# A change to a kernel

A Trainium2 kernel in Tile. Each change is traced through the code before it is run; then its result is given, and at the end why.

## The inputs

From the reference program:

~~~python
D_MODEL = 1024
BATCH = 1
SEQ = 512
DEPTH = 1
GRID_W = 64
CTX_LEN = 256
N_Q_HEADS = 8
N_KV_HEADS = 2
HEAD_DIM = 64
GROUP = N_Q_HEADS // N_KV_HEADS
ATTN_DIM = N_Q_HEADS * HEAD_DIM
KV_DIM = N_KV_HEADS * HEAD_DIM
CONV_DIM = D_MODEL - ATTN_DIM
MIX_DIM = ATTN_DIM + CONV_DIM
CONV_K = 3
OFF_K = ATTN_DIM
OFF_V = OFF_K + KV_DIM
OFF_B = OFF_V + KV_DIM
OFF_C = OFF_B + CONV_DIM
OFF_U = OFF_C + CONV_DIM
MIX_IN_DIM = OFF_U + CONV_DIM
D_FF = 2816
N_MOD = 9
ROPE_THETA = 10000.0
Q_BLOCK = 128
ATTN_SCALE = HEAD_DIM ** -0.5
EPS = 1e-6
CHUNK = 64
N_META = 16
DN_HEADS = 8
DN_DK = 128
DN_DV = 256
DN_CONV = 4
DN_QK = DN_HEADS * DN_DK
DN_V = DN_HEADS * DN_DV
SB_HEADS = 8
SB_DH = 128
SB_W = SB_HEADS * SB_DH
SB_BLOCK = 128
D_FF_2 = -(-8 * D_MODEL // (3 * 256)) * 256
PROJ_WIDTH = 2 * DN_QK + 2 * DN_V + 2 * DN_HEADS + 3 * SB_W + 2 * D_MODEL
RMS_EPS = 1e-6
L2_EPS = 1e-6
_drawn_inputs = setup_inputs
def setup_inputs(seed=0):
    out = dict(first_inputs(seed))
    for name, value in second_inputs(seed + 1).items():
        if name != "x":
            out[name + "_2"] = value
    return out
def setup_inputs(seed=0):
    import zlib
    import numpy as np
    out = dict(_drawn_inputs(seed))
    spreads = {}
    factors = {'norm_ffn1': 5.793,
     'q_norm': 8.0,
     'k_norm': 8.0,
     'attn_out_norm': 4.316,
     'conv_out_norm': 4.358,
     'norm_ffn2': 6.478,
     'norm_mix_gain_2': 4.062,
     'dn_out_norm_gain_2': 8.0,
     'sb_q_norm_gain_2': 27.492,
     'sb_k_norm_gain_2': 26.957,
     'norm_ffn_gain_2': 12.953}
    for name, (base, spread) in spreads.items():
        noise = np.random.default_rng([zlib.crc32(name.encode()), seed]).standard_normal(out[name].shape)
        drawn = base * np.exp(spread * noise) if base else spread * noise
        out[name] = __import__('jax').numpy.asarray(drawn.astype(out[name].dtype))
    for name, factor in factors.items():
        out[name] = (out[name] * factor).astype(out[name].dtype)
    return out
~~~

## The kernel

This version passes the check below. Parts that the changes do not touch are left out, as marked.

~~~python
from contextlib import ExitStack
import numpy as np
import concourse.bass as bass
import concourse.tile as tile
from concourse import mybir
F32 = mybir.dt.float32
F32R = mybir.dt.float32r
I32 = mybir.dt.int32
AF = mybir.ActivationFunctionType
ALU = mybir.AluOpType
AX = mybir.AxisListType
PSUM = bass.MemoryType.PSUM
P = 128
D = 1024
KD = 8
S = 512
C = 256
NM = 16
T = S + NM
# ... lines 20 to 38 left out
def consts():
# ... lines 40 to 54 left out
    pair = (i % 64) // 2
    cos = np.cos(ang)[:, pair].T.astype(np.float32)
    sin = np.sin(ang)[:, pair].T.astype(np.float32)
# ... lines 58 to 65 left out
def prepare(inp):
# ... lines 67 to 83 left out
    d = {
        "xt": np.ascontiguousarray(a["x"][0].T.reshape(KD, P, S)),
        "ctxt": np.ascontiguousarray(a["ctx"][0].T.reshape(KD, P, C)),
# ... lines 87 to 89 left out
        "wada": np.ascontiguousarray(a["w_ada"][0]),
# ... lines 91 to 95 left out
        "wbd": np.ascontiguousarray(a["w_branch_dn_2"][0].reshape(16, P, D)),
# ... lines 97 to 100 left out
INS = ["xt", "ctxt", "metat", "vec", "cst", "rope", "eye", "wada", "w1i", "w1o", "wmi", "wmo", "w2i", "w2o",
       "win", "wab", "wbd", "wbs", "wo", "w3i", "w3o"]
class K:
    def __init__(self, tc, d, dbg=None):
# ... lines 105 to 108 left out
        self.V, self.A, self.T = tc.nc.vector, tc.nc.scalar, tc.nc.tensor
# ... lines 110 to 121 left out
    def tt(self, out, a, b, op):
        return self.V.tensor_tensor(out=out, in0=a, in1=b, op=op)
    def stt(self, out, a, s, b, op0, op1):
        return self.V.scalar_tensor_tensor(out=out, in0=a, scalar=s, in1=b, op0=op0, op1=op1)
    def ts(self, out, a, s1, op0, s2=None, op1=None):
        if op1 is None:
            return self.V.tensor_scalar(out=out, in0=a, scalar1=s1, scalar2=None, op0=op0)
        return self.V.tensor_scalar(out=out, in0=a, scalar1=s1, scalar2=s2, op0=op0, op1=op1)
    def act(self, out, a, func, bias=0.0, scale=1.0, **kw):
        return self.A.activation(out=out, in_=a, func=func, bias=bias, scale=scale, **kw)
    def split(self, h, l, src):
        self.act(h, src, AF.Copy)
        self.tt(l, src, h.bitcast(F32), ALU.subtract)
    def wload(self, ap, n, pre=None):
        raw = self.perm.tile([P, 1024], F32, name="raw", tag="raw", bufs=3)
        if pre is not None:
            pre(raw)
        else:
            dst = raw[:, :n]
            if len(ap.shape) == 3 and ap.shape[1] * ap.shape[2] == n:
                dst = dst.rearrange("p (a b) -> p a b", b=ap.shape[2])
            self.nc.sync.dma_start(dst, ap)
        wh = self.perm.tile([P, 1024], F32R, name="wh", tag="wh", bufs=self.NW)
        wl = self.perm.tile([P, 1024], F32R, name="wl", tag="wl", bufs=self.NW)
        self.split(wh[:, :n], wl[:, :n], raw[:, :n])
        return wh, wl
    def run(self, jobs, bg=None, ahead=1):
        loaded = {}
        def load(i):
            if i < len(jobs) and i not in loaded:
                loaded[i] = [self.wload(*l) for l in jobs[i][0]]
        for i in range(len(jobs)):
            for j in range(i, i + ahead + 1):
                load(j)
            jobs[i][1](loaded.pop(i))
            if bg:
                bg(i)
    def mm3(self, out, w, y, start, stop):
        outs = out if isinstance(out, list) else [out]
        ys = y if isinstance(y, list) else [y]
        for i, (a, b) in enumerate(((0, 0), (0, 1), (1, 0))):
            for o, yy in zip(outs, ys):
                self.T.matmul(o, lhsT=w[a], rhs=yy[b], start=start and i == 0, stop=stop and i == 2)
    def gemm(self, outs, ws, nk, ys, k0=0, start=True, stop=True):
        for k in range(nk):
            wh, wl = ws[k // 8]
            c = (k % 8) * P
            self.mm3(outs, (wh[:, c:c + P], wl[:, c:c + P]), ys(k0 + k), start and k == 0, stop and k == nk - 1)
    def open_mm(self, bufs=2):
        self.es_mm.close()
        self.mmb = bufs
        self.pmm = self.es_mm.enter_context(self.tc.tile_pool(name="pmm", bufs=1, space=PSUM))
    def mmtile(self):
        return self.pmm.tile([P, 1024], F32, name="mm", tag="mm", bufs=self.mmb)
    def rsqrt(self, out, v, a):
        self.act(a, v, AF.Ln)
        self.act(out, a, AF.Exp, scale=-0.5)
        self.act(a, out, AF.Square)
        self.stt(v, v, -0.5, a, ALU.mult, ALU.mult)
        self.stt(out, v, 1.5, out, ALU.add, ALU.mult)
    def rsqrt_small(self, out, v, a, b):
        self.ts(a.bitcast(I32), v.bitcast(I32), 1, ALU.logical_shift_right)
        self.ts(out.bitcast(I32), a.bitcast(I32), -1.0, ALU.mult, float(0x5F3759DF), ALU.add)
        for _ in range(3):
            self.tt(a, out, out, ALU.mult)
            self.stt(b, v, -0.5, a, ALU.mult, ALU.mult)
            self.stt(out, b, 1.5, out, ALU.add, ALU.mult)
    def pin(self, after):
        with self.tc.issue_after(after.ins):
            return self.A.preload_act_table_set(NEXP)
    def sq_add(self, f, src, lo, hi, pool, scale=1.0):
        if f == 0:
            self.act(self.acc[:, lo:hi], src, AF.Square, scale=scale)
        else:
            q = pool.tile([P, hi - lo], F32, name="sq", tag=f"sq{hi - lo}", bufs=2)
            self.act(q, src, AF.Square, scale=scale)
            self.tt(self.acc[:, lo:hi], self.acc[:, lo:hi], q, ALU.add)
    def r_from_acc(self, r, spans, pool, bank, n=D):
        v = pool.tile([P, 770], F32, name="rv", tag="tg", bufs=1 if pool.name == "m1" else 2)
        a = pool.tile([P, 770], F32, name="ra", tag="tu", bufs=2)
        for i, (ca, cr, k) in enumerate(spans):
            ps = bank()
            self.T.matmul(ps[:, :k], lhsT=self.cs("ones"), rhs=self.acc[:, ca:ca + k], start=True, stop=True)
            self.ts(v[:, cr:cr + k], ps[:, :k], 1.0 / n, ALU.mult, EPS, ALU.add)
            o = slice(cr, cr + k)
            self.rsqrt(r[:, o], v[:, o], a[:, o])
    def make_y(self, k, src, gain, dh, dl):
        self.act(dh, src, AF.Copy, scale=gain)
        self.stt(dl, src, gain, dh.bitcast(F32), ALU.mult, ALU.subtract)
    def ffn(self, kind, w_in, w_out, groups, pool, fin, bg=None, early=None):
        A_, n = kind == "A", (768 if kind == "A" else 512)
        r = self.r
        hid = {}
        gu = {}
        def ys(k):
            y, z = self.yh[k], self.yl[k]
            if kind == "A":
                return [(y[:, :512], z[:, :512]), (self.ych[k], self.ycl[k])]
            if kind == "B":
                return [(y[:, :256], z[:, :256]), (y[:, 256:514], z[:, 256:514])]
# ... lines 222 to 231 stand in the diff
                self.V.tensor_copy(t[:, 512:514], ps[:, 768:770])
            else:
                self.tt(t[:, :512], ps[:, :512], r[:, :512], ALU.mult)
            return t
        parts = [(0, 0, 512, 512)] + ([(514, 512, 256, 513)] if A_ else [])
        def gate(f):
            def go(ws, ps=None):
# ... lines 239 to 245 stand in the diff
            return go
        def up(f, slot):
            def go(ws, ps=None):
# ... lines 249 to 255 stand in the diff
                for c, o, w, b in parts:
                    if kind == "C":
                        self.tt(t[:, c:c + w], t[:, c:c + w], g[:, c:c + w], ALU.mult)
                    else:
                        self.stt(t[:, c:c + w], t[:, c:c + w], t[:, b:b + 1], g[:, c:c + w], ALU.add, ALU.mult)
                    self.split(hh[:, o:o + w], hl[:, o:o + w], t[:, c:c + w])
                hid[f] = (hh, hl)
            return go
        def out(grp, f, last):
            def go(ws):
                ps = self.mmtile()
                pieces = lambda k: [(hid[grp[k]][0][:, o:o + w], hid[grp[k]][1][:, o:o + w]) for _, o, w, _ in parts]
                self.gemm([ps[:, o:o + w] for _, o, w, _ in parts], ws, len(grp), pieces)
                fin(f, ps, last)
            return go
        jobs = []
        for gi, grp in enumerate(groups):
            for i, f in enumerate(grp):
                jobs.append(([(w_in[f], 1024)], gate(f)))
                jobs.append(([(w_in[NF + f], 1024)], up(f, i)))
            for f in range(KD):
                jobs.append(([(w_out[f, :, grp[0]:grp[-1] + 1, :], len(grp) * P)], out(grp, f, gi == len(groups) - 1)))
        if early:
            early(jobs[0][1], jobs[1][1])
            jobs = jobs[2:]
        self.run(jobs, bg)
    def ada_dma(self, raw, m, k):
# ... lines 283 to 298 stand in the diff
        row = pool.tile([P, 1024], F32, name="row", tag="araw", bufs=2)
        self.act(row[:4, :512], ps[0][:4], AF.Copy)
        self.V.tensor_copy(row[:4, 512:], ps[1][:4])
        tp = psum.tile([P, 512], F32, name="sb", tag="b1", bufs=2)
        t = tp[:, :32].rearrange("p (f c) -> p f c", c=4)
        for f in range(KD):
            self.T.transpose(t[:, f, :], row[:4, f * P:(f + 1) * P], self.cs("ident")[:4, :4])
        for i, dst in enumerate((self.mx, self.mc)):
            self.ada_out(m, dst[:, m, :], t[:, :, i])
            self.tt(dst[:, m, :], dst[:, m, :], t[:, :, 2 + i], ALU.add)
    def ada_dve(self, m, pool, psum):
        n = 2 if m < 5 else 1
        acc = [pool.tile([P, 1024], F32, name="aacc", tag=f"aacc{i}", bufs=1) for i in range(n)]
        for k in range(KD):
            raw = pool.tile([P, 1024], F32, name="araw", tag="araw", bufs=2)
            self.ada_dma(raw, m, k)
            for i in range(n):
                c = self.csil[:, k, i:i + 1]
                if k == 0:
                    self.ts(acc[i], raw, c, ALU.mult)
                else:
                    self.stt(acc[i], raw, c, acc[i], ALU.mult, ALU.add)
            yield
        for i in range(n):
            dst = (self.mx, self.mc)[i]
            t = pool.tile([P, 1024], F32, name="atr", tag="araw", bufs=2)
            self.V.transpose(t, acc[i])
            rd = pool.tile([P, 32], F32, name="ard", tag="ard", bufs=2)
            self.V.tensor_reduce(out=rd, in_=t.rearrange("p (b j) -> p b j", j=32), axis=AX.X, op=ALU.add)
            ps = psum.tile([P, 512], F32, name="aps", tag="b0", bufs=2)
            self.T.matmul(ps[:, :32], lhsT=self.sel, rhs=rd, start=True, stop=True)
            for q in range(4):
                sl = slice(32 * q, 32 * q + 32)
                self.tt(dst[sl, m, :], ps[sl, :32].rearrange("p (t q) -> p t q", q=4)[:, :, q],
                        self.vec("b_ada", m * 8, 8)[sl], ALU.add)
            yield
    def ffn1(self):
        tc, nc = self.tc, self.nc
        with ExitStack() as es:
            pool = es.enter_context(tc.tile_pool(name="f1", bufs=1, side="left", reuse_waits="tile"))
            psum = es.enter_context(tc.tile_pool(name="pf1", bufs=1, space=PSUM))
            self.ctx = [pool.tile([P, C], F32, name="ctx", tag=f"ctx{k}") for k in range(KD)]
            cs = pool.tile([P, 16], F32, name="cs")
            nc.sync.dma_start(self.vect, self.d["vec"])
            nc.sync.dma_start(self.cst[:, :P], self.d["cst"][:, :P])
            self.csil = pool.tile([P, 8, 2], F32, name="csil")
            cc = self.vec("c", 0, 16)
            self.pre = self.pin(self.act(cs, cc, AF.Silu))
            self.V.tensor_copy(self.csil, cs.rearrange("p (c k) -> p k c", c=2))
            self.csr4 = pool.tile([P, 8, 4], F32R, name="csr4")
            self.split(self.csr4[:, :, :2], self.csr4[:, :, 2:], self.csil)
            def slots(k):
                wh = self.perm.tile([P, 1024], F32R, name="wh", tag="wh", bufs=self.NW)
                wl = self.perm.tile([P, 1024], F32R, name="wl", tag="wl", bufs=self.NW)
                return [(wh[:, h * 512:(h + 1) * 512], wl[:, h * 512:(h + 1) * 512]) for h in range(2)]
            def spare(k):
                i = 4 + 2 * (k % 2)
                return [tuple(pool.tile([P, 768], F32R, name=q, tag=f"{q}{i + h}")[:, :512] for q in ("hh", "hl")) for h in range(2)]
            def after_last(ap):
                last = self.last_load
                def dma(raw):
                    with tc.issue_after(last.ins):
                        nc.sync.dma_start(raw, ap)
                return dma
            nc.vector.memset(self.r[:, 512:514], 1.0)
            for _ in self.ada_pe(1, pool, psum, slots):
                pass
            w = [None, None]
            w[0] = self.wload(None, 1024, after_last(self.d["w1i"][0]))
            with tc.issue_after(self.last_load.ins):
                for k in range(KD):
                    nc.sync.dma_start(self.x[k], self.d["xt"][k])
                    nc.sync.dma_start(self.ctx[k], self.d["ctxt"][k])
            w[1] = self.wload(None, 1024, after_last(self.d["w1i"][NF]))
            ga = pool.tile([P, 2, 8], F32, name="ga")
            self.stt(ga[:, 0], self.mx[:, 1, :], 1.0, self.vec("norm_ffn1", 0, 8), ALU.add, ALU.mult)
            self.stt(ga[:, 1], self.mc[:, 1, :], 1.0, self.vec("norm_ffn1", 0, 8), ALU.add, ALU.mult)
            for k in range(KD):
                self.make_y(k, self.x[k], ga[:, 0, k:k + 1], self.yh[k][:, :512], self.yl[k][:, :512])
                self.make_y(k, self.ctx[k], ga[:, 1, k:k + 1], self.ych[k][:, 2:], self.ycl[k][:, 2:])
            nc.sync.dma_start(self.cst[:, P:], self.d["cst"][:, P:NPERM])
            def early(gate, up):
# ... lines 381 to 411 stand in the diff
                nc.sync.dma_start(self.sel, self.d["cst"][:, NPERM + P:])
            g2 = pool.tile([P, 2, 8], F32, name="g2")
            g4 = pool.tile([P, 2, 8], F32, name="g4")
            def rest():
                for m in range(2, 9):
                    yield from self.ada_dve(m, pool, psum)
                    if m == 2:
                        self.ts(g2[:, 0], self.mx[:, 2, :], 0.5, ALU.mult)
                        self.ts(g2[:, 1], self.mc[:, 2, :], 0.5, ALU.mult)
                    if m == 4:
                        for i, mm in enumerate((self.mx, self.mc)):
# ... lines 423 to 429 stand in the diff
                self.stt(self.ctx[f], ps[:, 512:768], g2[:, 1, f:f + 1], self.ctx[f], ALU.mult, ALU.add)
                if last:
                    self.dump("x1", f, self.x[f])
                    self.dump("c1", f, self.ctx[f])
                    self.make_y(f, self.x[f], g4[:, 0, f:f + 1], self.yh[f][:, :512], self.yl[f][:, :512])
                    self.make_y(f, self.ctx[f], g4[:, 1, f:f + 1], self.ych[f][:, 2:], self.ycl[f][:, 2:])
                    for i, m in ((0, self.mx), (1, self.mc)):
                        self.split(self.ych[f][:, i:i + 1], self.ycl[f][:, i:i + 1], m[:, 3, f:f + 1])
                        self.V.tensor_copy(self.yh[f][:, 512:514], self.ych[f][:, 0:2].bitcast(F32))
                        self.V.tensor_copy(self.yl[f][:, 512:514], self.ycl[f][:, 0:2].bitcast(F32))
                    self.sq_add(f, self.x[f], 0, 512, pool)
                    self.sq_add(f, self.ctx[f], 512, 768, pool)
            self.ffn("A", self.d["w1i"], self.d["w1o"], [list(range(0, 8)), list(range(8, 15)), list(range(15, 22))],
                     pool, fin, bg, early)
            for _ in gen:
                pass
    def mixer1(self, yc):
        tc, nc = self.tc, self.nc
        r = self.r
        W = self.d["wmi"]
        with ExitStack() as es:
            pool = es.enter_context(tc.tile_pool(name="m1", bufs=1, side="left", reuse_waits="tile"))
            es_p = es.enter_context(ExitStack())
            psum = es_p.enter_context(tc.tile_pool(name="pm1", bufs=1, space=PSUM))
            tg = "s"
            rope = pool.tile([P, 2 * S], F32, name="rope")
            nc.sync.dma_start(rope, self.d["rope"])
            cos, sin = rope[:, :S], rope[:, S:]
            blk = pool.tile([P, P], F32, name="blk")
            nc.sync.dma_start(blk, self.d["cst"][:, NPERM:NPERM + P])
            bank = lambda: psum.tile([P, 512], F32, name=tg, tag=tg, bufs=2)
            self.r_from_acc(r, [(0, 0, 512), (512, 514, 256)], pool, bank)
            nc.vector.memset(r[:, 512:514], 1.0)
            ksh = [pool.tile([P, S + C], F32R, name="ksh", tag=f"ksh{g}") for g in range(2)]
            ksl = [pool.tile([P, S + C], F32R, name="ksl", tag=f"ksl{g}") for g in range(2)]
            qs = [pool.tile([P, S], F32R, name="qs", tag=f"qs{h}") for h in range(8)]
            vs = pool.tile([P, 6, 2, P], F32R, name="vs")
            at = [pool.tile([P, S], F32, name="at", tag=f"at{j}") for j in range(4)]
            tv = pool.tile([P, 770], F32, name="tv")
            sct = [cos, sin, tv[:, :S], pool.tile([P, S], F32, name="sct")]
            v2 = lambda q: q.rearrange("p (a b) -> p a b", a=2)
            def ysA(k):
                return [(self.yh[k][:, :512], self.yl[k][:, :512]), (self.ych[k], self.ycl[k])]
            def ysB(k):
                y, z = self.yh[k], self.yl[k]
                return [(y[:, :256], z[:, :256]), (y[:, 256:514], z[:, 256:514])]
            def kv_in(ws):
                ps = self.mmtile()
                self.gemm([ps[:, :512], ps[:, 512:770]], ws, KD, ysA)
                t = pool.tile([P, 770], F32, name="tg", tag="tg", bufs=1)
                self.tt(t, ps[:, :770], r, ALU.mult)
                o = pool.tile([P, 768], F32, name="ko", tag="to", bufs=2)
                self.act(o[:, :512], t[:, :512], AF.Identity, bias=t[:, 512:513])
                self.act(o[:, 512:], t[:, 514:], AF.Identity, bias=t[:, 513:514])
                return o
            def x_in(ws, out):
                ps = self.mmtile()
                self.gemm([ps[:, :256], ps[:, 512:770]], ws, KD, ysB)
                t = pool.tile([P, 770], F32, name="tg", tag="tg", bufs=1)
                self.V.tensor_copy(t[:, 512:513], ps[:, 768:769])
                self.tt(v2(t[:, :512]), v2(ps)[:, :, :256], v2(r[:, :512]), ALU.mult)
                self.act(out, t[:, :512], AF.Identity, bias=t[:, 512:513])
            def head_norm(o, n, gain):
                q = pool.tile([P, 770], F32, name="tu", tag="tu", bufs=2)
                self.act(q[:, :n], o, AF.Square)
                v = tv
                for c in range(0, n, 512):
                    w = min(512, n - c)
                    ps = bank()
                    self.T.matmul(ps[:, :w], lhsT=blk, rhs=q[:, c:c + w], start=True, stop=True)
                    self.ts(v[:, c:c + w], ps[:, :w], 1.0 / 64, ALU.mult, EPS, ALU.add)
                a = pool.tile([P, 770], F32, name="tu", tag="tu", bufs=2)
                self.rsqrt(q[:, :n], v[:, :n], a[:, :n])
                self.stt(o, o, gain, q[:, :n], ALU.mult, ALU.mult)
            def apply_rope(o):
                q = pool.tile([P, 770], F32, name="tu", tag="tu", bufs=2)[:, :512]
                self.V.stream_shuffle(q, o, [i ^ 1 for i in range(32)])
                self.tt(q, q, sin, ALU.mult)
                self.tt(o, o, cos, ALU.mult)
                self.tt(o, o, q, ALU.add)
            def job_k(ws):
# ... lines 511 to 513 left out
                for g in range(2):
                    a, b = slice(64 * g, 64 * g + 64), slice(64 - 64 * g, 128 - 64 * g)
                    for dst in (a, b):
                        self.act(ksh[g][dst], o[a], AF.Copy)
                    for dst in (a, b):
                        self.tt(ksl[g][dst], o[a], ksh[g][a].bitcast(F32), ALU.subtract)
            def job_v(ws):
                o = kv_in(ws)
                for c0, n in ((0, 4), (4, 2)):
                    ps = psum.tile([P, 512], F32, name="pt", tag="t", bufs=2)
                    for c in range(n):
                        self.T.transpose(ps[:, c * P:(c + 1) * P], o[:, (c0 + c) * P:(c0 + c + 1) * P], self.cs("ident"))
                    src = ps[:, :n * P].rearrange("p (c g d) -> p c g d", c=n, g=2)
                    for g in range(2):
                        self.split(vs[:, c0:c0 + n, g, 0:64], vs[:, c0:c0 + n, g, 64:128], src[:, :, g, :])
            def job_q(j):
                def go(ws):
# ... lines 531 to 534 left out
                    for e in range(2):
                        a, b = slice(64 * e, 64 * e + 64), slice(64 - 64 * e, 128 - 64 * e)
                        t = qs[2 * j + e]
                        self.act(t[a], o[a], AF.Copy)
# ... lines 539 to 546 left out
            psum = es_p.enter_context(tc.tile_pool(name="pm2", bufs=1, space=PSUM))
            tg, ns2 = "t", 1
            p2 = es.enter_context(tc.tile_pool(name="m2", bufs=1, side="right", reuse_waits="tile"))
            def unit(h, half):
                g, e, j = h // 4, h % 2, h // 2
                pr = []
                for qt in range(2):
                    q0 = (half * 2 + qt) * P
                    lq = qs[h][:, q0:q0 + P]
                    sx = psum.tile([P, 1024], F32, name="sx", tag="s2", bufs=ns2)
# ... lines 557 to 560 left out
                    self.V.tensor_reduce(out=st[:, 0:1], in_=sx[:, :768], axis=AX.X, op=ALU.max)
# ... lines 562 to 564 left out
                    self.V.reciprocal(st[:, 6:7], st[:, 3:4])
                    self.act(pt, pt, AF.Copy, scale=st[:, 6:7])
# ... lines 567 to 569 left out
                for c in range(3):
                    ps = psum.tile([P, 512], F32, name="pt", tag="t", bufs=2)
# ... lines 572 to 577 left out
                    self.split(h_, l_, ps)
                    pp.append((h_, l_))
                yield
                ps = psum.tile([P, 512], F32, name="pt", tag="t", bufs=2)
# ... lines 582 to 586 left out
                self.act(tmp[:64], ps[64:, :256], AF.Copy)
# ... lines 588 to 608 left out
            def job_in(nm, j):
                def go(ws):
                    t = p2.tile([P, 514], F32, name=nm, tag=nm, bufs=1) if nm != "cc" else pool.tile([P, 768], F32, name=nm, tag="to", bufs=2)
                    if nm == "cu":
# ... lines 613 to 622 left out
                    elif nm == "cc":
# ... lines 624 to 636 left out
            def normed(src, gain, dst):
                rr = pool.tile([P, 770], F32, name="to", tag="to", bufs=2)
                self.r_from_acc(rr, [(0, 0, 512)], pool, bank, n=512)
                for j in range(4):
                    t = pool.tile([P, 770], F32, name="tu", tag="tu", bufs=2)[:, :512]
                    self.stt(t, src[j], self.vec(gain, j), rr[:, :512], ALU.mult, ALU.mult)
                    self.split(*dst[j], t)
# ... lines 644 to 646 left out
            def job_out(ops, f, last):
                def go(ws):
# ... lines 649 to 651 left out
                    if last:
                        t = pool.tile([P, 770], F32, name="tu", tag="tu", bufs=2)[:, :512]
                        self.tt(t, ps[:, :512], ra[:, :512], ALU.mult)
                    self.stt(self.x[f], t, self.mx[:, 5, f:f + 1], self.x[f], ALU.mult, ALU.add)
                    if last:
                        self.dump("x2", f, self.x[f])
                        self.make_y(f, self.x[f], g7[:, f:f + 1], self.yh[f][:, :512], self.yl[f][:, :512])
                        for i in range(2):
                            self.split(self.yh[f][:, 512 + i:513 + i], self.yl[f][:, 512 + i:513 + i], self.mx[:, 6, f:f + 1])
# ... lines 661 to 665 left out
            ra = pool.tile([P, 770], F32, name="to", tag="to", bufs=2)
            def finish(ws):
                for _ in gen:
                    pass
                self.r_from_acc(ra, [(512, 0, 512)], pool, bank, n=512)
# ... lines 671 to 674 left out
            self.r_from_acc(self.r, [(0, 0, 512)], pool, bank)
    def ffn2(self):
        tc, nc = self.tc, self.nc
        with ExitStack() as es:
# ... lines 679 to 695 left out
            self.act(ms, meta, AF.Square)
            self.sm = self.perm.tile([P, NM], F32, name="sm")
            self.V.tensor_reduce(out=self.sm, in_=ms.rearrange("p k t -> p t k"), axis=AX.X, op=ALU.add)
    def mixer2(self, upto):
        tc, nc, d = self.tc, self.nc, self.d
        es = ExitStack()
        with es:
# ... lines 703 to 714 left out
            p1 = es_1.enter_context(tc.tile_pool(name="p1", bufs=1, side="right", reuse_waits="tile"))
# ... lines 716 to 728 left out
            self.T.matmul(ps[:, :512], lhsT=self.cs("ones"), rhs=self.acc[:, :512], start=True, stop=True)
            self.T.matmul(ps[:, 512:], lhsT=self.cs("ones"), rhs=self.acc[:, 512:], start=True, stop=True)
            self.ts(v[:, NM:], ps[:, :512], 1.0 / D, ALU.mult, EPS, ALU.add)
            ps2 = q1.tile([P, 512], F32, name="z", tag="z", bufs=2)
            self.T.matmul(ps2[:, :NM], lhsT=self.cs("ones"), rhs=self.sm, start=True, stop=True)
            self.ts(v[:, :NM], ps2[:, :NM], 1.0 / D, ALU.mult, EPS, ALU.add)
# ... lines 735 to 737 left out
            self.act(a2[:, NM:], r1[:, NM:], AF.Square)
            self.tt(a2[:, NM:], ps[:, 512:], a2[:, NM:], ALU.mult)
            self.ts(a2[:, NM:], a2[:, NM:], 1.0 / D, ALU.mult, EPS, ALU.add)
# ... lines 741 to 743 left out
            self.V.tensor_copy(R[:, :NM], r1[:, :NM])
# ... lines 745 to 762 left out
            def pre_ab(raw):
                nc.vector.memset(raw, 0.0)
                nc.sync.dma_start(raw.rearrange("p (k c) -> p k c", c=P)[:, :, :16], d["wab"])
            def job_ab(ws):
# ... lines 767 to 774 left out
                self.V.tensor_copy(ab[:, :4], ps[:, :64].rearrange("p (c x) -> p c x", c=4))
                self.V.tensor_copy(ab[:16, 4], ps[:16, 64:80])
# ... lines 777 to 810 left out
            self.V.tensor_copy(col[:, :, :4], ps[:, :10].rearrange("p (a c) -> p a c", a=2)[:, :, :4])
            self.V.tensor_copy(col[:16, :, 4:], ps[:16, :10].rearrange("p (a c) -> p a c", a=2)[:, :, 4:])
# ... lines 813 to 815 left out
            def job_k(h):
                def go(ws):
                    ps = mT()
                    self.gemm([ps[:, :264], ps[:, 512:776]], ws, KD, ysT)
                    src = v2(ps)[:, :, :264]
                    hh = p1.tile([P, T], F32R, name="kh", tag="kh", bufs=2)
                    hl = p1.tile([P, T], F32R, name="kl", tag="kl", bufs=2)
                    self.split(v2(hh), v2(hl), src)
                    q = pu()
                    self.act(v2(q), src, AF.Square)
# ... lines 826 to 829 left out
                    w5 = lambda nm: p1.tile([P, 5], F32, name=nm, tag=nm, bufs=2)
                    nk, rk = w5("nk"), w5("rk")
                    self.V.tensor_copy(nk[:, 4:], col[:, 1, 4:])
# ... lines 833 to 835 left out
                    heads[h].update(k=(hh, hl), rk=rk)
                return go
            def job_q(h):
                def go(ws):
# ... lines 840 to 842 left out
                    self.act(t, ps[:, :512], AF.Copy)
                    self.act(q, t, AF.Square)
# ... lines 845 to 850 left out
                    hh = p1.tile([P, S], F32R, name="qh", tag="qh", bufs=2)
                    hl = p1.tile([P, S], F32R, name="ql", tag="ql", bufs=2)
                    self.split(hh, hl, t)
                    heads[h]["q"] = (hh, hl)
                return go
            def job_sv(h):
                def go(ws):
# ... lines 858 to 860 left out
                    self.act(v2(t), v2(ps)[:, :, :264], AF.Copy)
# ... lines 862 to 866 left out
                    self.split(vh[:, :4], vl[:, :4], ps.rearrange("p (c x) -> p c x", c=4))
                    ps = q1.tile([P, 512], F32, name="z", tag="z", bufs=2)
                    self.T.transpose(ps[:16, :P], t[:, 512:], self.cs("ident"))
                    self.split(vh[:16, 4], vl[:16, 4], ps[:16, :P])
# ... lines 871 to 873 left out
            def scr(nm, m, c0):
                i = turn[nm] = 1 - turn.get(nm, 1)
                return self.x[2 * ("sa", "ls", "lk", "xs").index(nm) + i][:m, c0:]
            def sb_head(h):
# ... lines 878 to 884 left out
                def first(j):
                    m, c0 = min(P, T - P * j), max(0, P * j - NM)
                    z = q1.tile([P, 512], F32, name="z", tag="z", bufs=2)[:m, c0:]
                    self.mm3(z, (kh[:, P * j:P * j + m], kl[:, P * j:P * j + m]), (qh[:, c0:], ql[:, c0:]), True, True)
                    xs, sa, ls, lk = scr("xs", m, c0), scr("sa", m, c0), scr("ls", m, c0), scr("lk", m, c0)
                    self.act(xs, z, AF.Copy, scale=rk[:m, j:j + 1])
# ... lines 891 to 898 left out
                    self.split(lkh, lkl, lk)
                    return m, c0, ls, lkh, lkl
                def second(j, m, c0, ls, lkh, lkl):
# ... lines 902 to 909 left out
                    wh = p1.tile([P, 512], F32R, name="wh", tag="wh", bufs=2)[:m, c0:]
                    wl = p1.tile([P, 512], F32R, name="wl", tag="wl", bufs=2)[:m, c0:]
                    rc = col[:m, 0, j:j + 1]
                    self.act(wh, ls, AF.Copy, scale=rc)
                    self.stt(wl, ls, rc, wh.bitcast(F32), ALU.mult, ALU.subtract)
                    for i, (a, b) in enumerate(((vh, wh), (vh, wl), (vl, wh))):
# ... lines 916 to 924 left out
                self.split(osb[h][0], osb[h][1], pv)
# ... lines 926 to 963 left out
            def job_gd(f):
                def go(ws):
# ... lines 966 to 971 left out
                    self.act(bd[f], t, AF.Copy)
# ... lines 973 to 985 left out
            for f in range(KD):
                self.split(mgh[f], mgl[f], ms[f])
# ... lines 988 to 997 left out
    def delta(self, es, eg, gl, kdl, beta, g5, bd, first, free, tail, last):
# ... lines 999 to 1006 left out
        def bank(tag="d"):
            return qd.tile([P, 512], F32, name=tag, tag=tag, bufs=2)
        def tile_(tag, n, bufs=1, dt=F32):
# ... lines 1010 to 1016 left out
        def conv(ws, wname, j, nj, out, c0):
# ... lines 1018 to 1023 left out
            self.act(u, t[:, c0:c0 + n], AF.Copy, scale=w(0))
# ... lines 1025 to 1052 left out
        def prep(h):
# ... lines 1054 to 1061 left out
            ps = bank()
            self.T.matmul(ps, lhsT=cs("ti"), rhs=G, start=True, stop=True)
            self.act(G, ps, AF.Exp)
            ps = bank()
# ... lines 1066 to 1070 left out
            self.act(u, kt, AF.Square)
            u2 = tile_("cu", T, 2)
            self.act(u2[:, :S], qt, AF.Square)
            ps = bank()
# ... lines 1075 to 1095 left out
            ps = bank()
# ... lines 1097 to 1102 left out
            ps = bank()
# ... lines 1104 to 1109 left out
            LD, X, tmp = self.acc, tile_("X", 256), tile_("xt", 256)
# ... lines 1111 to 1114 left out
            ps = bank()
            for c in range(4):
                self.T.matmul(ps[:, c * P:(c + 1) * P], lhsT=ch(kt, c), rhs=ch(qt, c, 0), start=True, stop=True)
            ps2 = bank()
# ... lines 1119 to 1123 left out
            ps, psm = bank(), bank()
# ... lines 1125 to 1128 left out
            for c in range(4):
                self.act(kd[:, c * P:(c + 1) * P], ps[:, c * P:(c + 1) * P], AF.Copy, scale=kdl[:, c, h:h + 1])
            self.act(kdm[:16], psm[:16, :P], AF.Copy, scale=kdl[:16, 4, h:h + 1])
# ... lines 1132 to 1143 left out
            self.V.tensor_copy(XQ[:68].rearrange("p (c i) -> p c i", i=32), X[:68].rearrange("p (i c) -> p c i", c=8))
# ... lines 1145 to 1155 left out
        def inverse(h):
# ... lines 1157 to 1162 left out
            ps = bank()
            for c in range(4):
                self.T.transpose(c_(ps, c), c_(XT, c), idn)
            self.act(X, ps, AF.Copy)
            self.tt(m3(M), m3(L), bc(cs("m5")), ALU.mult)
            ps = bank()
            for c in range(4):
                self.T.matmul(c_(ps, c), lhsT=c_(M, c), rhs=c_(XT, c), start=True, stop=True)
            self.act(t1, ps, AF.Copy)
            yield
            ps, ps2 = bank(), bank()
# ... lines 1174 to 1180 left out
            ps = bank()
            for c in range(4):
                self.T.matmul(c_(ps, c), lhsT=c_(M, c), rhs=c_(XT, c), start=True, stop=True)
            self.act(t1, ps, AF.Copy)
            ps = bank()
# ... lines 1186 to 1189 left out
        def values(h, half):
# ... lines 1191 to 1195 left out
            ps, psm = bank("e"), bank("e")
# ... lines 1197 to 1199 left out
            for c in range(4):
                self.act(vb[:, c * 256 + half * P:c * 256 + (half + 1) * P], ps[:, c * P:(c + 1) * P], AF.Copy, scale=co[:, c:c + 1])
            self.act(vbm[:16, half * P:(half + 1) * P], psm[:16, :P], AF.Copy, scale=co[:16, 4:5])
        def scan(h):
# ... lines 1204 to 1206 left out
            ps = bank("e")
            self.T.matmul(ps[:16, :256], lhsT=s["XTm"][:16, :16], rhs=s["vbm"][:16], start=True, stop=True)
            vn = tile_("vn", 256, 2)
            self.act(vn[:16], ps[:16, :256], AF.Copy)
            ps = bank("e")
            self.T.matmul(ps[:, :256], lhsT=s["kdm"][:16], rhs=vn[:16], start=True, stop=True)
            S0 = tile_("S", 256, 2)
            self.act(S0, ps[:, :256], AF.Copy)
# ... lines 1215 to 1217 left out
            for c in range(4):
                ps = bank("e")
# ... lines 1220 to 1224 left out
                self.act(oq, ps[:, 256:], AF.Copy, scale=co[:, 18 + c:19 + c])
                yield
                ps = bank("e")
                self.T.matmul(ps[:, :256], lhsT=ch(XT, c, 0), rhs=vi, start=True, stop=True)
                vn = tile_("vn", 256, 2)
                self.act(vn, ps[:, :256], AF.Copy)
                yield
                ps = bank("e")
# ... lines 1233 to 1240 left out
                sq = tile_("oq", 256, 2)
                self.act(sq, oc, AF.Square, accum_out=so[:, c:c + 1])
# ... lines 1243 to 1251 left out
        def gated(h):
            s = st[h]
            og = []
            for half in range(2):
                ps = bank("e")
# ... lines 1257 to 1262 left out
                self.split(gh, gl_, z)
                og.append((gh, gl_))
            s["og"] = og
        def job_b(h, part):
            def go(ws):
                (wh, wl), og = ws[0], st[h]["og"]
                for j in range(4):
                    f = 4 * part + j
                    ps = self.mmtile()
                    for i in range(2):
                        c = i * 512 + j * P
                        self.mm3([ps[:, :512]], (wh[:, c:c + P], wl[:, c:c + P]), [og[i]], i == 0, i == 1)
                    if h == 0:
                        self.act(bd[f], ps[:, :512], AF.Copy)
# ... lines 1277 to 1310 left out
    def ffn3(self):
        tc, nc = self.tc, self.nc
        with ExitStack() as es:
            pool = es.enter_context(tc.tile_pool(name="f3", bufs=1, side="left", reuse_waits="tile"))
            psum = es.enter_context(tc.tile_pool(name="pf3", bufs=1, space=PSUM))
            self.r_from_acc(self.r, [(0, 0, 512)], pool, lambda: psum.tile([P, 512], F32, name="sb"))
# ... lines 1317 to 1321 left out
    def body(self, upto=9):
        tc, nc = self.tc, self.nc
        with ExitStack() as es:
            perm = self.perm = es.enter_context(tc.tile_pool(name="perm", bufs=1, side="left", reuse_waits="tile"))
# ... lines 1326 to 1328 left out
            self.vect = perm.tile([P, NV], F32, name="vec")
            self.cst = perm.tile([P, NPERM], F32, name="cst")
            self.cstr = perm.tile([P, 2 * P], F32R, name="cstr")
            self.x = [perm.tile([P, S], F32, name=f"x{k}", tag=f"x{k}") for k in range(KD)]
            self.yh = [perm.tile([P, T], F32R, name=f"yh{k}", tag=f"yh{k}") for k in range(KD)]
            self.yl = [perm.tile([P, T], F32R, name=f"yl{k}", tag=f"yl{k}") for k in range(KD)]
            self.mx = perm.tile([P, 9, 8], F32, name="mx")
            self.mc = perm.tile([P, 5, 8], F32, name="mc")
            self.acc = perm.tile([P, 2 * S], F32, name="acc")
            self.r = perm.tile([P, 2 + S + C], F32, name="r")
            self.last_silu = None
            yc = es.enter_context(ExitStack())
            pyc = yc.enter_context(tc.tile_pool(name="yc", bufs=1, side="right", reuse_waits="tile"))
            self.ych = [pyc.tile([P, 2 + C], F32R, name=f"ych{k}", tag=f"ych{k}") for k in range(KD)]
            self.ycl = [pyc.tile([P, 2 + C], F32R, name=f"ycl{k}", tag=f"ycl{k}") for k in range(KD)]
# ... lines 1344 to 1360 left out
def kernel(**inputs):
# ... lines 1362 to 1371 left out
    return np.ascontiguousarray(res.reshape(D, S).T).reshape(1, S, D)
~~~

## The check

Each version is built for the chip and then run in the instruction-level simulator with its race detector on. The run must end, and the outputs must be finite and agree with the reference within bounds. A version can fail by a data race, a semaphore race, a deadlock, NaN or inf, wrong values, a read of memory that it has not written, or a refusal by the build. The simulator fills memory that was never written with NaN and refuses most reads of bytes that still belong to an earlier tile. Tile gives a tile its slot at its first write; tiles of one tag take their slots in the order in which the code first writes them, while other ready work may be reordered; a deadlock over slots is found when the kernel is built.

## Change 1, to the kernel above

~~~diff
--- before.py
+++ after.py
@@ -222,10 +222,15 @@
             return [(y[:, :512], z[:, :512])]
         def outs(ps):
             return {"A": [ps[:, :512], ps[:, 512:770]], "B": [ps[:, :256], ps[:, 512:770]], "C": [ps[:, :512]]}[kind]
-        def scaled(ps, nm):
+        def scaled(ps, nm, more=False):
             t = pool.tile([P, 770], F32, name=nm, tag=nm, bufs=2)
             if kind == "A":
+                if more:
+                    e = pool.tile([P, 2], F32, name="more", tag="more", bufs=2)
+                    self.V.tensor_copy(e, ps[:, 770:772])
                 self.tt(t, ps[:, :770], r, ALU.mult)
+                if more:
+                    self.tt(t[:, 512:514], t[:, 512:514], e, ALU.add)
             elif kind == "B":
                 v = lambda q: q.rearrange("p (a b) -> p a b", a=2)
                 self.tt(v(t[:, :512]), v(ps)[:, :, :256], v(r[:, :512]), ALU.mult)
@@ -239,7 +244,7 @@
                 if ps is None:
                     ps = self.mmtile()
                     self.gemm(outs(ps), ws, KD, ys)
-                t = scaled(ps, "tg")
+                t = scaled(ps, "tg", ws is None)
                 for c, o, w, b in parts:
                     self.last_silu = self.act(t[:, c:c + w], t[:, c:c + w], AF.Silu, bias=0.0 if kind == "C" else t[:, b:b + 1])
                 gu[f] = t
@@ -249,7 +254,7 @@
                 if ps is None:
                     ps = self.mmtile()
                     self.gemm(outs(ps), ws, KD, ys)
-                t = scaled(ps, "tu")
+                t = scaled(ps, "tu", ws is None)
                 g = gu.pop(f)
                 hh = pool.tile([P, n], F32R, name="hh", tag=f"hh{slot}")
                 hl = pool.tile([P, n], F32R, name="hl", tag=f"hl{slot}")
@@ -283,16 +288,25 @@
         return self.nc.sync.dma_start(raw, self.d["wada"][k * P:(k + 1) * P, m * D:(m + 1) * D])
     def ada_out(self, m, dst, src):
         self.tt(dst, src, self.vec("b_ada", m * 8, 8), ALU.add)
+    def ada_raw(self, m, k, pool):
+        src = self.d["wada"][k * P:(k + 1) * P, m * D:(m + 1) * D]
+        if m == 0 and k < 4:
+            raw = [pool.tile([P, 768], F32, name="hr", tag=f"{q}{k}")[:, :512] for q in ("hh", "hl")]
+            for h in range(2):
+                self.nc.sync.dma_start(raw[h], src[:, h * 512:(h + 1) * 512])
+            return raw
+        if m == 0 or k % 5 < 3:
+            raw = self.perm.tile([P, 1024], F32, name="raw", tag="raw", bufs=3)
+        else:
+            raw = pool.tile([P, 1024], F32, name="araw", tag="araw", bufs=2)
+        self.last_load = self.nc.sync.dma_start(raw, src)
+        return [raw[:, :512], raw[:, 512:]]
     def ada_pe(self, m, pool, psum, halves):
         ps = [psum.tile([P, 512], F32, name="ap", tag="b0", bufs=2) for _ in range(2)]
         for k in range(KD):
-            if k % 5 < 3:
-                raw = self.perm.tile([P, 1024], F32, name="raw", tag="raw", bufs=3)
-            else:
-                raw = pool.tile([P, 1024], F32, name="araw", tag="araw", bufs=2)
-            self.last_load = self.ada_dma(raw, m, k)
+            raws = self.ada_raw(m, k, pool)
             for h, (wh, wl) in enumerate(halves(k)):
-                self.split(wh, wl, raw[:, h * 512:(h + 1) * 512])
+                self.split(wh, wl, raws[h])
                 for i, w in enumerate((wh, wl)):
                     self.T.matmul(ps[h][:4], lhsT=self.csr4[:, k, :], rhs=w, start=k == 0 and i == 0, stop=k == KD - 1 and i == 1)
             yield
@@ -381,31 +395,37 @@
                 ys = lambda k: [(self.yh[k][:, :512], self.yl[k][:, :512]), (self.ych[k][:, 2:], self.ycl[k][:, 2:])]
                 ps = [self.mmtile(), self.mmtile()]
                 outs = [[p[:, :512], p[:, 514:770]] for p in ps]
+                two = lambda p: p[:, 508:1024].rearrange("p (a b) -> p a b", b=258)[:, :, 4:6]
                 gen = self.ada_pe(0, pool, psum, spare)
                 for k in range(KD):
                     self.mm3(outs[0], (w[0][0][:, k * P:(k + 1) * P], w[0][1][:, k * P:(k + 1) * P]), ys(k), k == 0, k == KD - 1)
                 for k in range(KD):
                     self.mm3(outs[1], (w[1][0][:, k * P:(k + 1) * P], w[1][1][:, k * P:(k + 1) * P]), ys(k), k == 0, k == KD - 1)
                     next(gen)
-                    q = self.acc if k == 0 else pool.tile([P, 770], F32, name="sq", tag="tg" if k % 2 else "tu", bufs=2)
-                    self.act(q[:, :512], self.x[k], AF.Square)
-                    self.act(q[:, 512:768], self.ctx[k], AF.Square)
-                    if k:
-                        nc.gpsimd.tensor_tensor(out=self.acc[:, :768], in0=self.acc[:, :768], in1=q[:, :768], op=ALU.add)
-                self.r_from_acc(self.r, [(0, 0, 512), (512, 514, 256)], pool, lambda: psum.tile([P, 512], F32, name="sb", tag="b1", bufs=2))
+                    for j in range(2 * k, min(2 * k + 2, KD)):
+                        q = self.acc if j == 0 else pool.tile([P, 770], F32, name="sq", tag="tg" if j % 2 else "tu", bufs=2)
+                        self.act(q[:, :512], self.x[j], AF.Square)
+                        self.act(q[:, 512:768], self.ctx[j], AF.Square)
+                        if j:
+                            nc.gpsimd.tensor_tensor(out=self.acc[:, :768], in0=self.acc[:, :768], in1=q[:, :768], op=ALU.add)
+                    if k == KD - 2:
+                        bank = lambda: psum.tile([P, 512], F32, name="sb", tag="b1", bufs=2)
+                        self.r_from_acc(self.r, [(0, 0, 512), (512, 514, 256)], pool, bank)
                 for _ in gen:
                     pass
-                sh = [pool.tile([P, 8, 2], F32R, name=f"sh{i}") for i in range(2)]
+                sh = pool.tile([P, 8, 2, 2], F32R, name="sh")
                 for i, m in ((0, self.mx), (1, self.mc)):
-                    self.split(sh[0][:, :, i], sh[1][:, :, i], m[:, 0, :])
-                for k in range(KD):
-                    self.act(self.ych[k][:, :2], sh[0][:, k, :].bitcast(F32), AF.Copy)
-                    self.V.tensor_copy(self.ycl[k][:, :2], sh[1][:, k, :].bitcast(F32))
+                    self.split(sh[:, :, 0, i], sh[:, :, 1, i], m[:, 0, :])
                 for p, (wh, wl), post in zip(ps, w, (gate, up)):
                     for k in range(KD):
                         c = slice(k * P, (k + 1) * P)
-                        self.mm3(p[:, 512:514], (wh[:, c], wl[:, c]), (sh[0][:, k, :], sh[1][:, k, :]), k == 0, k == KD - 1)
+                        pair = [(two(p), wh[:, c], sh[:, k], k == 0, k == KD - 1), (p[:, 512:514], wl[:, c], sh[:, k, 0], False, False)]
+                        for o, a, b, start, stop in pair if k == 0 else pair[::-1]:
+                            self.T.matmul(o, lhsT=a, rhs=b, start=start, stop=stop)
                     post(None, p)
+                for k in range(KD):
+                    self.act(self.ych[k][:, :2], sh[:, k, 0].bitcast(F32), AF.Copy)
+                    self.V.tensor_copy(self.ycl[k][:, :2], sh[:, k, 1].bitcast(F32))
                 self.act(self.cstr[:, 0:P], self.cs("sl"), AF.Copy)
                 self.act(self.cstr[:, P:2 * P], self.cs("ti"), AF.Copy)
                 self.sel = pool.tile([P, P], F32, name="sel")
@@ -423,7 +443,7 @@
                             self.stt(g4[:, i], mm[:, 4, :], 1.0, self.vec("norm_mix", 0, 8), ALU.add, ALU.mult)
             gen = rest()
             def bg(i):
-                if i > 1:
+                if i > 2:
                     next(gen, None)
             def fin(f, ps, last):
                 self.stt(self.x[f], ps[:, :512], g2[:, 0, f:f + 1], self.x[f], ALU.mult, ALU.add)
~~~

### Trace

1. The diff, hunk by hunk.
- `scaled`: new argument `more`. It adds a [P,2] tile under tag `more`, copied from `ps[:, 770:772]` and added into `t[:, 512:514]`.
- `gate`, `up`: pass `ws is None`.
- `ada_raw`: for m = 0, k < 4, half tiles under tags `hh0..3`, `hl0..3`, with two DMAs. For m = 0, k ≥ 4, the `raw` tag. Otherwise the old choice. `ada_pe` uses `raws[h]`.
- `early`: squares run two per trip, `r_from_acc` moves to k = 6, and `sh` becomes one [P,8,2,2] tile. The shift matmuls write through `two(p)` plus `p[:, 512:514]`. The writes of `ych/ycl[:, :2]` move below the posts.
- `bg`: `i > 1` becomes `i > 2`.

2. Geometry of `two`. `p[:, 508:1024]` has 516 columns, which is 2 × 258. Slice 4:6 gives 508+4 = 512, 513 and 508+258+4 = 770, 771. The mm tile is [P,1024] fp32, so bank 1 of it covers 512..1023 and all four columns lie in one bank. The output is [P,2,2] and the moving operand `sh[:, k]` is [P,2,2], so the shapes agree. Index a = 0 takes the high parts and a = 1 the low parts. Both operands are F32R, written by `split` through F32R outputs. The view itself is sound.

3. Accumulation in that bank. The earlier group in 514:770 ended with stop at k = 7. For k = 0 the order is `two(p)` with start=True, then `p[:, 512:514]` with `wl` and start=False. By the Trainium skill's PSUM page, the first one clears the bank's bits but not its data, overwrites 512, 513, 770 and 771, and sets their bits. Data in 514:770 stays and is not accumulated again. The second then adds `wl·hi` to 512:514. For k = 1..7 the pair is reversed, `wl` first and `two(p)` second, both without start, and all bits are set, so both add. At k = 7 the last instruction is `two(p)` with stop=True, covering every column of the group. Could the reversal put a non-start write first? Only for k > 0, where that is right.

4. Value. Columns 512:514 hold Σ wh·hi + wl·hi; columns 770:772 hold Σ wh·lo. The old `mm3` summed those three products. In `scaled`, `self.tt(t, ps[:, :770], r, ALU.mult)` multiplies 512:514 by `r[:, 512:514]`, set to 1.0 by the memset and outside both spans of `r_from_acc` (0..511 and 514..769). Adding `e` completes the sum. The Silu bias `t[:, b:b+1]` and the `stt` scalar in `up` come after the add, and Tile tracks that dependency.

5. Is 770:772 ever read unwritten? `more` is true only when `ws is None`, which happens only in `post(None, p)`, after the eight pairs for that p. Later jobs of kind A pass real `ws`, and their two shift columns go through `ps[:, 512:770]`. Each new Vector instruction has at most one PSUM input: the copy reads PSUM and the add reads SBUF twice. While `scaled` reads p0, TensorE writes p1, which lies in other banks. Same-bank pairs of engines are serialized by Tile.

6. `ada_raw`, m = 1: k = 0,1,2,5,6,7 use `raw` and 3,4 use `araw`, as before. `last_load` is set each time, so after k = 7 it is the last DMA, which `after_last` and the `issue_after` block need before m = 0 starts. For m = 0, k < 4 it is not updated, but nothing printed reads it after that.

7. Tag overlap with `spare`. `spare(k)` uses i = 4 + 2(k%2), so tags 4, 5 for even k and 6, 7 for odd k. The raw halves use 0..3. They are disjoint. The tiles have 768 columns of 4 bytes, the size of `hh`/`hl` in kind A. Next use of `hh0` is in `up(0, 0)`, first written in the second post, after the splits that read the raw half; its slot then waits for that release. Raw halves 1..3 precede `up` of f = 1..3 in the same way. Each half is filled by its own DMA: `raw[h]` from `src[:, h*512:(h+1)*512]`, both [P,512].

8. Deadlock over slots. On the sync queue the order is `x`, `ctx`, `w1i`, then eight half DMAs into tags with no earlier tile, then four loads through `raw` (3 bufs). Those slots were last held by `w[0]`, `w[1]` and the m = 1 loads, released by splits that need no m = 0 result. Splits into `spare` slots at k wait for matmuls of k−2, which stand earlier on TensorE and need `csr4` and the splits of k−2. No cycle appears.

9. Squares. k = 0 gives j = 0,1; k = 1 gives 2,3; k = 3 gives 6,7; k = 4 gives range(8, 8), empty; k = 7 gives range(14, 8), empty. All eight are covered once, with `acc` written directly at j = 0. At k = 6, `r_from_acc` follows the last add. It takes two `b1` tiles while `ada_pe` holds the two `b0` tiles; `tp` takes `b1` later, after the release. Tags `tg`, `tu` have two slots, and `rv`, `ra` are finished before `scaled` needs more. PSUM stays at 4 + 4 banks.

10. `sh` and the generator. `next(gen)` runs eight times and the rest is drained, so `mx[:, 0]` and `mc[:, 0]` exist before `split`. `split(sh[:, :, 0, i], sh[:, :, 1, i], m[:, 0, :])` writes 8 elements at step 4; over i = 0, 1 all 32 elements are filled. The `ych/ycl[:, :2]` writes now follow the posts. Who reads those columns earlier? The early `ys` uses `[:, 2:]` and the shift matmuls use `sh`. The first reader is the first regular job, after `early` returns.

11. `bg` starting at i = 3: does `g2` still exist before `fin` reads it? After `jobs[2:]`, group 0 has 14 gate/up jobs, indices 0..13, and the first `out` job is 14. `ada_dve(2)` yields 8 + 2 = 10 times, so `g2` is written in the 11th `next`. Calls begin at i = 3, so the 11th is at i = 13. `run` calls `bg(13)` before job 14, so the write precedes the read with no trip to spare. `g4` comes on call 31, at i = 33; the last `out` jobs are 58..65. Total yields are 30 + 36 = 66. The loop makes 63 calls and `for _ in gen` finishes the rest.

12. Space: `more` adds two small slots and `sh` merges two tiles into one. Growth is tiny, and the total cannot be formed from the printed lines.

13. Weighing. Riskiest are the `g2` write at the last possible trip, closed by the count 3 + 10 = 13 < 14, and the split output in 512:514 and 770:772, closed by the start flag at k = 0 falling on the instruction that covers all four columns. No fault remains on the printed lines, so the forecast is a pass.

Verdict before the run: it passes the check (chance of passing: 88 in 100).

### Result

The version passed the check.

## Why change 1 passed

A near version read memory that it had not written, or went out of bounds:

~~~text
RuntimeError: Attempt to read data for sbuf tensor g2_314 (id: 96) accessed memory that's uninitialized
~~~

From that version to this one (the hunks that bear on the fault; 3 others are left out):

~~~diff
--- before.py
+++ after.py
@@ -431,5 +444,5 @@
             gen = rest()
             def bg(i):
-                if i > 3:
+                if i > 2:
                     next(gen, None)
             def fin(f, ps, last):
~~~

The tightest place is the first read of `g2`. `fin` reads `g2[:, 0, f:f + 1]`, but `g2` is written only inside `rest()`, after `yield from self.ada_dve(m, pool, psum)` for m = 2. With `n = 2 if m < 5 else 1`, that generator yields 8 + 2 = 10 times, so the write comes in the 11th `next(gen, None)`.

Group 0 keeps 14 gate and up jobs after `jobs = jobs[2:]`, indices 0 to 13; the first `out` job is 14. `run` calls `bg(i)` after job i. With `if i > 2:` the calls start at i = 3 and the 11th falls at i = 13, just before job 14.

In the near version, `if i > 3:` makes only ten calls by i = 13; the 11th follows job 14, whose `fin` has already read `g2`. The message names `g2_314` as uninitialized, which fits. Three other hunks between the two versions are not printed; the printed one is enough to move the write past the read. The deciding rule comes from the code's order of writes and reads and from the message: a write traced after the read cannot supply it.

The trace in hindsight. The forecast was right. Step 11 decided it: it counted ten yields, placed the 11th call at i = 13 and noted "no trip to spare", which the near run bears out.

Step 8 is false where it says the `raw` slots are "released by splits that need no m = 0 result". Four m = 0 loads pass through three slots: k = 4, 5, 6 take those of the m = 1 k = 7 load, `w[0]` and `w[1]`, and k = 7 follows m = 0, k = 4. That split waits only on its own load and on earlier matmuls, so no cycle follows. Step 8 also gives an order other than the code's: in the code the `w1i[0]` load comes before those of `x` and `ctx`, and only the `w1i[NF]` load comes after them. This does not change the result either.

The pass settles the doubts on slots and unwritten reads in the simulator. The chip was not run.

To carry over. When a change moves the start of a background generator stepped once per job, count its yields up to each tile it writes, and compare that call's index with the first job that reads the tile.
